# Starting the first expert picks inside the query-projection loop, with a remapped gather ring and four modulation columns moved later

A Trainium2 kernel in raw Bass, reviewed for correctness before it was run.

## The reference

~~~python
import jax, jax.numpy as jnp
from jax import lax
import numpy as np
D_MODEL = 1024
BATCH = 1
SEQ = 256
DEPTH = 2
HEAD_DIM = 64
BLOCK = 128
SWA_Q_HEADS = 8
SWA_KV_HEADS = 2
SWA_GROUP = SWA_Q_HEADS // SWA_KV_HEADS
SWA_WINDOW = 128
SB_HEADS = 8
ROPE_THETA = 10000.0
SWA_WIDTH = SWA_Q_HEADS * HEAD_DIM
SWA_KV_WIDTH = SWA_KV_HEADS * HEAD_DIM
SB_WIDTH = SB_HEADS * HEAD_DIM
N_BRANCHES = 2
OFF_K_SWA = SWA_WIDTH
OFF_V_SWA = OFF_K_SWA + SWA_KV_WIDTH
OFF_Q_SB = OFF_V_SWA + SWA_KV_WIDTH
OFF_K_SB = OFF_Q_SB + SB_WIDTH
OFF_V_SB = OFF_K_SB + SB_WIDTH
OFF_GATE_SWA = OFF_V_SB + SB_WIDTH
OFF_GATE_SB = OFF_GATE_SWA + D_MODEL
IN_COLS = OFF_GATE_SB + D_MODEL
IN_SPLITS = (OFF_K_SWA, OFF_V_SWA, OFF_Q_SB, OFF_K_SB, OFF_V_SB, OFF_GATE_SWA, OFF_GATE_SB)
PEER_HEADS = 8
PEER_NKEYS = 128
PEER_EXPERTS = PEER_NKEYS * PEER_NKEYS
PEER_TOPK = 16
PEER_QDIM = 256
PEER_HALF = PEER_QDIM // 2
PEER_CHUNK = 128
N_MOD = 6
NORM_EPS = 1e-6
NEG_INF = -1e30
kernel_name = "hybrid_swa_stickbreak_peer_adaln"
def rms_norm(x, g):
    x32 = x.astype(jnp.float32)
    y = x32 * lax.rsqrt(jnp.mean(x32 * x32, axis=-1, keepdims=True) + NORM_EPS)
    return (y * g.astype(jnp.float32)).astype(x.dtype)
def apply_rope(x, positions):
    dh = x.shape[-1]
    half = dh // 2
    inv_freq = jnp.power(ROPE_THETA, -jnp.arange(half, dtype=jnp.float32) * (2.0 / dh))
    ang = positions.astype(jnp.float32)[..., None] * inv_freq
    cos = jnp.cos(ang)[:, :, None, :]
    sin = jnp.sin(ang)[:, :, None, :]
    x32 = x.astype(jnp.float32)
    x1, x2 = x32[..., :half], x32[..., half:]
    return jnp.concatenate([x1 * cos - x2 * sin, x2 * cos + x1 * sin], axis=-1).astype(x.dtype)
def sliding_window_attention(q, k, v, sinks):
    B, S = q.shape[0], q.shape[1]
    nb = S // BLOCK
    qb = q.reshape(B, nb, BLOCK, SWA_KV_HEADS, SWA_GROUP, HEAD_DIM)
    def banded(t):
        tb = t.reshape(B, nb, BLOCK, SWA_KV_HEADS, HEAD_DIM)
        prev = jnp.pad(tb, ((0, 0), (1, 0), (0, 0), (0, 0), (0, 0)))[:, :-1]
        return jnp.concatenate([prev, tb], axis=2)
    kw, vw = banded(k), banded(v)
    scores = jnp.einsum('bnqhgd,bnkhd->bnhgqk', qb, kw).astype(jnp.float32) * (HEAD_DIM ** -0.5)
    qi = jnp.arange(BLOCK)[:, None] + BLOCK
    kj = jnp.arange(2 * BLOCK)[None, :]
    diff = qi - kj
    in_window = (diff >= 0) & (diff < SWA_WINDOW)
    key_abs = jnp.arange(nb)[:, None] * BLOCK - BLOCK + kj
    valid = in_window[None] & (key_abs >= 0)[:, None, :]
    scores = jnp.where(valid[None, :, None, None], scores, NEG_INF)
    sink = jnp.broadcast_to(
        sinks.astype(jnp.float32).reshape(1, 1, SWA_KV_HEADS, SWA_GROUP, 1, 1),
        scores.shape[:-1] + (1,))
    probs = jax.nn.softmax(jnp.concatenate([scores, sink], axis=-1), axis=-1)[..., :-1]
    out = jnp.einsum('bnhgqk,bnkhd->bnqhgd', probs.astype(v.dtype), vw)
    return out.reshape(B, S, SWA_WIDTH)
def stick_breaking_attention(q, k, v):
    B, S = q.shape[0], q.shape[1]
    nb = S // BLOCK
    qb = q.reshape(B, nb, BLOCK, SB_HEADS, HEAD_DIM).transpose(1, 0, 3, 2, 4)
    kt = k.transpose(0, 2, 1, 3)
    vt = v.transpose(0, 2, 1, 3)
    kpos = jnp.arange(S)
    def one_block(args):
        q_blk, blk = args
        z = jnp.einsum('bhqd,bhkd->bhqk', q_blk, kt).astype(jnp.float32) * (HEAD_DIM ** -0.5)
        qpos = blk * BLOCK + jnp.arange(BLOCK)
        strict = kpos[None, :] < qpos[:, None]
        log_1m = jnp.where(strict, jax.nn.log_sigmoid(-z), 0.0)
        between = lax.cumsum(log_1m, axis=3, reverse=True) - log_1m
        attn = jnp.where(strict, jnp.exp(jax.nn.log_sigmoid(z) + between), 0.0)
        return jnp.einsum('bhqk,bhkd->bhqd', attn.astype(vt.dtype), vt)
    out = lax.map(one_block, (qb, jnp.arange(nb)))
    return out.transpose(1, 0, 3, 2, 4).reshape(B, S, SB_WIDTH)
def peer_ffn(h, w_q, sub_keys, u, v):
    B, S, D = h.shape
    q = (h @ w_q).reshape(B, S, PEER_HEADS, 2, PEER_HALF)
    sk = jnp.einsum('bshpd,hpnd->bshpn', q, sub_keys).astype(jnp.float32)
    top_s, top_i = lax.top_k(sk, PEER_TOPK)
    n_cand = PEER_TOPK * PEER_TOPK
    cand_s = (top_s[..., 0, :, None] + top_s[..., 1, None, :]).reshape(B, S, PEER_HEADS, n_cand)
    cand_i = (top_i[..., 0, :, None] * PEER_NKEYS + top_i[..., 1, None, :]).reshape(B, S, PEER_HEADS, n_cand)
    best_s, best_pos = lax.top_k(cand_s, PEER_TOPK)
    expert_idx = jnp.take_along_axis(cand_i, best_pos, axis=-1)
    gates = jax.nn.softmax(best_s, axis=-1)
    n_sel = PEER_HEADS * PEER_TOPK
    nc = (B * S) // PEER_CHUNK
    h_c = h.reshape(nc, PEER_CHUNK, D)
    idx_c = expert_idx.reshape(nc, PEER_CHUNK, n_sel)
    g_c = gates.astype(h.dtype).reshape(nc, PEER_CHUNK, n_sel)
    def chunk(args):
        hc, ic, gc = args
        act = jax.nn.gelu(jnp.einsum('tkd,td->tk', jnp.take(u, ic, axis=0), hc), approximate=False)
        return jnp.einsum('tk,tkd->td', gc * act, jnp.take(v, ic, axis=0))
    return lax.map(chunk, (h_c, idx_c, g_c)).reshape(B, S, D)
def setup_inputs(seed: int = 0) -> dict:
    key = jax.random.key(seed)
    ks = jax.random.split(key, 20)
    f32 = jnp.float32
    d = D_MODEL
    x = jax.random.normal(ks[0], (BATCH, SEQ, d), f32)
    c = jax.random.normal(ks[1], (BATCH, d), f32)
    offsets = jax.random.randint(ks[2], (BATCH, 1), 0, 512, dtype=jnp.int32)
    positions = (offsets + jnp.arange(SEQ, dtype=jnp.int32)[None, :]).astype(jnp.int32)
    ada_w = jax.random.normal(ks[3], (DEPTH, d, N_MOD * d), f32) * d ** -0.5
    ada_b = jax.random.normal(ks[4], (DEPTH, N_MOD * d), f32) * 0.02
    norm1_g = 1.0 + 0.02 * jax.random.normal(ks[5], (DEPTH, d), f32)
    w_in = jax.random.normal(ks[6], (DEPTH, d, IN_COLS), f32) * d ** -0.5
    swa_sinks = jax.random.normal(ks[7], (DEPTH, SWA_Q_HEADS), f32) * 0.5
    w_branch_swa = jax.random.normal(ks[8], (DEPTH, SWA_WIDTH, d), f32) * SWA_WIDTH ** -0.5
    w_branch_sb = jax.random.normal(ks[9], (DEPTH, SB_WIDTH, d), f32) * SB_WIDTH ** -0.5
    w_out = jax.random.normal(ks[10], (DEPTH, d, d), f32) * d ** -0.5
    norm2_g = 1.0 + 0.02 * jax.random.normal(ks[11], (DEPTH, d), f32)
    peer_wq = jax.random.normal(ks[12], (DEPTH, d, PEER_HEADS * PEER_QDIM), f32) * d ** -0.5
    peer_subkeys = jax.random.normal(ks[13], (DEPTH, PEER_HEADS, 2, PEER_NKEYS, PEER_HALF), f32) * PEER_HALF ** -0.5
    peer_u = jax.random.normal(ks[14], (DEPTH, PEER_EXPERTS, d), f32) * d ** -0.5
    peer_v = jax.random.normal(ks[15], (DEPTH, PEER_EXPERTS, d), f32) * PEER_HEADS ** -0.5
    final_g = 1.0 + 0.02 * jax.random.normal(ks[16], (d,), f32)
    return {"x": x, "c": c, "positions": positions, "ada_w": ada_w, "ada_b": ada_b,
            "norm1_g": norm1_g, "w_in": w_in, "swa_sinks": swa_sinks,
            "w_branch_swa": w_branch_swa, "w_branch_sb": w_branch_sb, "w_out": w_out,
            "norm2_g": norm2_g, "peer_wq": peer_wq, "peer_subkeys": peer_subkeys,
            "peer_u": peer_u, "peer_v": peer_v, "final_g": final_g}
def reference(x, c, positions, ada_w, ada_b, norm1_g, w_in, swa_sinks, w_branch_swa, w_branch_sb,
              w_out, norm2_g, peer_wq, peer_subkeys, peer_u, peer_v, final_g):
    B, S = x.shape[0], x.shape[1]
    c_act = jax.nn.silu(c)
    for l in range(DEPTH):
        mod = c_act @ ada_w[l] + ada_b[l]
        shift1, scale1, gate1, shift2, scale2, gate2 = [m[:, None, :] for m in jnp.split(mod, N_MOD, axis=-1)]
        h = rms_norm(x, norm1_g[l]) * (1.0 + scale1) + shift1
        proj = h @ w_in[l]
        q_a, k_a, v_a, q_b, k_b, v_b, g_a, g_b = jnp.split(proj, IN_SPLITS, axis=-1)
        q_a = apply_rope(q_a.reshape(B, S, SWA_Q_HEADS, HEAD_DIM), positions)
        k_a = apply_rope(k_a.reshape(B, S, SWA_KV_HEADS, HEAD_DIM), positions)
        y_a = sliding_window_attention(q_a, k_a, v_a.reshape(B, S, SWA_KV_HEADS, HEAD_DIM), swa_sinks[l])
        y_b = stick_breaking_attention(q_b.reshape(B, S, SB_HEADS, HEAD_DIM),
                                       k_b.reshape(B, S, SB_HEADS, HEAD_DIM),
                                       v_b.reshape(B, S, SB_HEADS, HEAD_DIM))
        merged = (jax.nn.sigmoid(g_a) * (y_a @ w_branch_swa[l])
                  + jax.nn.sigmoid(g_b) * (y_b @ w_branch_sb[l]))
        x = x + gate1 * (merged @ w_out[l])
        h2 = rms_norm(x, norm2_g[l]) * (1.0 + scale2) + shift2
        x = x + gate2 * peer_ffn(h2, peer_wq[l], peer_subkeys[l], peer_u[l], peer_v[l])
    return rms_norm(x, final_g)
_drawn_inputs = setup_inputs
def setup_inputs(seed=0):
    import zlib
    import numpy as np
    out = dict(_drawn_inputs(seed))
    spreads = {}
    factors = {'swa_sinks': 5.8, 'final_g': 2.815}
    for name, (base, spread) in spreads.items():
        noise = np.random.default_rng([zlib.crc32(name.encode()), seed]).standard_normal(out[name].shape)
        drawn = base * np.exp(spread * noise) if base else spread * noise
        out[name] = __import__('jax').numpy.asarray(drawn.astype(out[name].dtype))
    for name, factor in factors.items():
        out[name] = (out[name] * factor).astype(out[name].dtype)
    return out
~~~

## The kernel before

This version passed the check below.

Parts that the change does not touch are left out, as marked.

~~~python
from contextlib import ExitStack
import numpy as np
import concourse.bass as bass
from concourse import mybir
F32 = mybir.dt.float32
F32R = mybir.dt.float32r
BF16 = mybir.dt.bfloat16
I32 = mybir.dt.int32
U32 = mybir.dt.uint32
ACT = mybir.ActivationFunctionType
ALU = mybir.AluOpType
AX = mybir.AxisListType
P = 128
D = 1024
KD = D // P
T = 256
TT = T // P
HD = 64
CH = KD * P
RAW = 4
W = 4
AHEAD = 3
POOL_LOW = 2
N_QA, N_V, N_QB, N_G, N_BR, N_OUT, N_WQ = 5, 5, 8, 16, 8, 8, 16
SPLITS = N_QA + N_V + N_QB + N_G + N_BR + N_OUT + N_WQ
N_ADA, N_ADA1 = 48, 16
N_ADA2 = N_ADA - N_ADA1
ADA_FIRST = (0, 1, 2, 3, 4, 7, 9)
ADA_HEADS = len(ADA_FIRST)
ADA_STEPS = tuple(range(24))
ADA_BR = (1, 3, 5)
ADA_OUT = ADA_HEADS + len(ADA_STEPS) + len(ADA_BR)
ADA_WQ = (0, 0, 4, 5, 10, 11)
TOPK_WQ = ((1, 0, 0), (2, 0, 1), (3, 0, 2), (3, 0, 3), (6, 1, 0), (7, 1, 1), (8, 1, 2), (9, 1, 3),
           (12, 2, 0), (12, 2, 1), (13, 2, 2), (13, 2, 3))
LOOK = 3
EXP_WQ = 6
SA = 4
AP = 2
AB = SA // AP
M_QA = 0
M_V = M_QA + N_QA
M_QB = M_V + N_V
M_G = M_QB + N_QB
M_BR = M_G + N_G
M_OUT = M_BR + N_BR
M_WQ = M_OUT + N_OUT
assert ADA_OUT + N_OUT + len(ADA_WQ) == N_ADA
assert N_QA == N_V and RAW == W and SPLITS % 2 == 0 and M_V % 2 == 1
E_QA = 0
E_V = E_QA + N_QA
E_QB = E_V + N_V
E_WQ = E_QB + N_QB + N_G
E_SK = E_WQ + N_WQ
EVACS = E_SK
assert EVACS % 2 == 0
HALF = 64
PAIRS = 8
SWA = 4
BLOCKS = ((0, P), (P, 384))
UNITS = 16
PICKS = 16
SLOTS = UNITS * PICKS
RING = 14
LATE = 6
RING_BIG = RING - LATE
DIAGS = 8
GROUP = 4
ROW = 2 * D
EXPERTS = 128 * 128
SHORT = [(n, n + 2) for n in range(SLOTS - PICKS, SLOTS - 2, 2)] + [(SLOTS - 2, SLOTS - 1), (SLOTS - 1, SLOTS)]
GROUP_OF = [(n, n + GROUP) for n in range(0, SLOTS - PICKS, GROUP)] + SHORT
GROUPS = len(GROUP_OF)
EARLY = SLOTS // TT + 16
C_ID, C_TRI, C_ROT = 0, 128, 256
C_SWB = 384
C_SBB = C_SWB + 384
C_ONE = C_SBB + 384
C_IOTA = C_ONE + P
C_MISC = C_IOTA + 128
NCONST = C_MISC + 4
B_QK = 0
B_VT = B_QK + 13 * T
B_GT = B_VT + TT * 640
B_Y = B_GT + 16 * T
B_MG = B_Y + KD * T
B_AT = B_MG + KD * T
RU = 8
B_SQ = B_GT
B_ADA0 = B_SQ + 8 * T
B_H = B_Y
HB = HALF * T
B_QP = RING_BIG * ROW
QP = 4
B_SKV = B_QP + QP * T
B_Q = B_SKV + 16 * 256
B_SUB = 2 * HB - 16 * P
B_RMS = B_SUB - T
B_ADA = B_RMS - SA * CH
K_CUT, K_VAL, K_CAND, K_CCUT, K_REC, K_BEST8, K_POS = 0, 128, 160, 416, 672, 736, 752
K_BEST = 768
K_RECS = K_BEST + 256
K_PRES = K_RECS + 64
K_EXP = K_PRES + 32
K_SUM = K_EXP + 256
Q_DIAG = B_Q
Q_IDX = Q_DIAG + DIAGS * P
Q_DOT = Q_IDX + SLOTS
Q_ACT = Q_DOT + SLOTS
Q_NEG = Q_ACT + SLOTS
B_TK = Q_NEG + UNITS
B_CACT = max(B_AT + RU * 4 * 384, B_TK + K_SUM + 32)
B_SMALL = B_CACT + D
assert B_SMALL + 184 <= B_ADA
assert B_MG + 14 * CH <= B_CACT and B_ADA0 + 2 * CH <= B_Y and B_CACT + D <= B_ADA and 2 * CH == ROW
B_YT0 = B_QP
B_YT1 = B_SKV
B_OUT0 = B_SKV + D
B_SQT = B_QP
NEG = -1e30
LOWEST = -3.0e38
# ... lines 122 to 124 left out
PI_DOWN = 3.1415925
ROUND = 12582912.0
def constants():
# ... lines 128 to 137 left out
    c[:, C_SWB + P:C_SWB + P + T] = np.where((diff >= 0) & (diff < 128), 0.0, NEG)
    before = np.where(a[:, None] < a[None, :], 0.0, NEG)
    c[:, C_SBB:C_SBB + P] = before
    c[:, C_SBB + T:C_SBB + 384] = before
    c[:, C_ONE:C_ONE + P] = 1.0
    c[:, C_IOTA:C_IOTA + P] = a[None, :]
# ... lines 144 to 149 left out
def build(nc, depth, consts, stream, ada, ada_pairs, subkeys, params, xT, cB, pos, final_g, pairs, outT):
    with ExitStack() as ctx:
        def sb(name, shape, dt=F32):
            return ctx.enter_context(nc.sbuf_tensor(name, shape, dt))
        def sem(name):
            return ctx.enter_context(nc.semaphore(name))
        big = sb("big", [P, 2 * HB])
        raw = sb("raw", [P, RAW, CH])
        with nc.sbuf_tensor("wsp", [P, W, 2, CH], F32R) as wsp, nc.sbuf_tensor("hs", [P, 2, KD * T], F32R) as hs:
# ... lines 159 to 166 left out
        acc = ctx.enter_context(nc.psum_tensor("acc", [P, 2, 512], F32))
        pg = ctx.enter_context(nc.psum_tensor("pg", [P, 2, 512], F32))
        yac = ctx.enter_context(nc.psum_tensor("yac", [P, 4, 512], F32))
# ... lines 170 to 180 left out
        vtok_ready = sem("vtok_ready")
        ada_free = sem("ada_free")
        hi_done = sem("hi_done")
        split_done = sem("split_done")
        chunk_done = sem("chunk_done")
        acc_free = sem("acc_free")
        pg_free = sem("pg_free")
# ... lines 188 to 216 left out
        index_done = sem("index_done")
        row_in = [sem(f"row_in{r}") for r in range(RING)]
        h2tok_done = sem("h2tok_done")
        dot_done = sem("dot_done")
        gelu_done = sem("gelu_done")
        weight_done = sem("weight_done")
        diag_done = sem("diag_done")
        slot_done = sem("slot_done")
        gexp_done = sem("gexp_done")
        y0tok_taken = sem("y0tok_taken")
# ... lines 227 to 254 left out
        sinks = par[:, 64:72]
        def adab(g, n=CH):
            return col(B_ADA + g * CH, n)
        def ada_first(a):
            return col(B_MG + a * CH if a < 14 else B_ADA0 + (a - 14) * CH, CH)
        def qk(c):
            return col(B_QK + c * T, T)
        def vtok(t):
            return col(B_VT + t * 640, 640)
        def att(u, b):
            return col(B_AT + (u * 4 + b) * 384, 384)
        def pair(p, b):
            return col(B_AT + ((p % (RU // 2)) * 4 + b) * 768, 768).rearrange("p (a c) -> p a c", a=2)
        def both(constant):
            return constant.unsqueeze(1).to_broadcast([P, 2, 384])
        def top(base, n):
            return col(B_TK + base, n)
        def row(L, n):
            r = n % RING
            if r < RING_BIG:
                return col(r * ROW, ROW)
            r -= RING_BIG
            return late[:, nth(L, SPLITS, SPLITS + r) % W if r < W else r, :]
        def diag(n):
            return col(Q_DIAG + n % DIAGS * P, P)
        class Steps:
            def __init__(self, eng, s):
                self.eng, self.s, self.n = eng, s, 0
            def mark(self, ins):
                self.n += 1
                ins.then_inc(self.s, 1)
            def join(self):
                self.eng.wait_ge(self.s, self.n)
            def link(self, ins):
                self.mark(ins)
                self.join()
            def clear(self):
                if self.n:
                    self.join()
                    self.eng.sem_clear(self.s)
                    self.n = 0
        def nth(L, per_layer, k, i=0, per=0):
            return L * per_layer + i * per + k
        def ada_columns(L):
            return N_ADA if L + 1 < depth else N_ADA2
        def split(L, m, part, lo, hi):
            return wsp[:, nth(L, SPLITS, m) % W, part, lo:hi]
        def rows_landed(eng, L, n):
            per_layer = len(range(n % RING, SLOTS, RING))
            eng.wait_ge(row_in[n % RING], nth(L, per_layer * 16, (n // RING + 1) * 16))
        def token_half(tensor, t, k0=0, k1=KD):
            return tensor.rearrange("p (k t) -> p k t", t=T)[:, k0:k1, t * P:(t + 1) * P]
        def raw_landed(eng, L, n, i=0):
            n = nth(L, SPLITS, n, i, 4)
            eng.wait_ge(landed[n % RAW], (n // RAW + 1) * 16)
        def act_high(act, L, m, i=0):
            raw_landed(act, L, m, i)
            act.wait_ge(chunk_done, nth(L, SPLITS, m + 1, i, 4))
            nc.scalar.activation(split(L, m, 0, 0, CH), raw[:, nth(L, SPLITS, m) % RAW, :],
                                 ACT.Copy).then_inc(hi_done, 1)
        def dve_low(dve, L, m, i=0):
            dve.wait_ge(hi_done, nth(L, SPLITS, m + 1, i, 4))
            nc.vector.tensor_tensor(split(L, m, 1, 0, CH), raw[:, nth(L, SPLITS, m) % RAW, :],
                                    split(L, m, 0, 0, CH).bitcast(F32),
                                    ALU.subtract).then_inc(split_done, 1)
        def chunk_split(pe, L, m, i=0):
            pe.wait_ge(split_done, nth(L, SPLITS, m + 1, i, 4))
        def chunk_used(eng, L, m, i=0):
            eng.wait_ge(chunk_done, nth(L, SPLITS, W + m + 1, i, 4))
        TERMS = ((0, 1), (1, 0), (0, 0))
        def product(pe, out, m, k0=0, k1=KD, L=None, source=None):
            mm = None
            for k in range(k0, k1):
                if source is not None:
                    pe.wait_ge(src_done, nth(L, 4 * KD, source * KD + k + 1))
                for n, (a, b) in enumerate(TERMS):
                    mm = pe.matmul(out, split(L, m, a, k * P, (k + 1) * P), hs[:, b, k * T:(k + 1) * T],
                                   start=(k == k0 and n == 0), stop=(k == k1 - 1 and n == 2))
# ... lines 333 to 335 left out
        def _(sp):
# ... lines 337 to 339 left out
            def load(n, L, i, per):
                n = nth(L, SPLITS, n, i, per)
                sp.dma_start(raw[:, n % RAW, :], stream[n, :, :]).then_inc(landed[n % RAW], 16)
            def load_next(L, n, i=0, per=4):
                sp.wait_ge(split_done, nth(L, SPLITS, n - RAW + 1, i, per))
                load(n, L, i, per)
            def load_first(k):
# ... lines 347 to 364 left out
            for L in range(depth):
                for n in range(RAW, SPLITS):
                    load_next(L, n)
                    if L and n == M_QB:
                        sp.dma_start(col(B_SUB, 2 * CH), subkeys[L, :, :]).then_inc(subkeys_in, 16)
                if L + 1 < depth:
                    load_next(L, SPLITS)
                    load_next(L, SPLITS + 1)
                    sp.wait_ge(topk_done, (L + 1) * UNITS)
                    sp.dma_start(par[:, :], params[L + 1, :, :]).then_inc(params_in, 16)
                    rows_landed(sp, L, SLOTS - 1)
                    load_next(L, SPLITS + 2)
                    load_next(L, SPLITS + 3)
            sp.wait_ge(out0_done, 1)
            sp.dma_start(outT[0, :, :], col(B_OUT0, KD * P)).then_inc(out_stored, 16)
# ... lines 380 to 385 left out
        def _(pe):
            pe.sem_inc(chunk_done, W)
            def ssq(norm):
                for k in range(KD):
# ... lines 390 to 393 left out
            def ssq_half(L, t):
                for k in range(KD):
                    if t == 0 and k == 0:
                        pe.wait_ge(sq0_done, L + 1)
                    elif t == 1 and k % 4 == 0:
                        pe.wait_ge(sq1_done, 2 * L + k // 4 + 1)
                    mm = pe.matmul(yac[:, 1, t * P:(t + 1) * P], ones, col(B_SQT + k * P, P),
                                   start=(k == 0), stop=(k == KD - 1))
                mm.then_inc(ssq_done if t == 1 else ssq0_done, 1)
            def turn(L, t, source):
                for k in range(KD):
                    if t == 0 and k == 0:
                        pe.wait_ge(y0tok_taken, L + 1)
                    elif t == 1 and k % 4 == 0:
                        pe.wait_ge(ytok_taken[k // 4], L + 1)
                    mm = pe.transpose(pg[:, k // 4, k % 4 * P:(k % 4 + 1) * P], col(source + k * P, P), ident)
# ... lines 410 to 413 left out
            def by_features(L, m, e, i=0, source=None):
                pe.wait_ge(acc_free, nth(L, EVACS, e + 1, i, 4))
                chunk_split(pe, L, m, i)
                product(pe, acc[:, e % 2, 0:T], m, L=L, source=source).then_inc(chunk_done, 1)
            def first_two(L, m, e, source):
                outs = [acc[:, (e + c) % 2, 0:T] for c in range(2)]
# ... lines 420 to 428 left out
                for c in range(2):
                    for k in range(KD):
                        if c == 0:
                            pe.wait_ge(src_done, nth(L, 4 * KD, source * KD + k + 1))
                        mm = pe.matmul(outs[c], split(L, m + c, 0, k * P, (k + 1) * P), hs[:, 1, k * T:(k + 1) * T],
                                       start=False, stop=(k == KD - 1))
                    mm.then_inc(chunk_done, 1)
            def rotate(L, n):
                c = n if n < 4 else 12
# ... lines 438 to 441 left out
            def v_by_tokens(L, j):
# ... lines 443 to 445 left out
                for t in range(TT):
# ... lines 447 to 454 left out
                    else:
                        mm.then_inc(chunk_done, 2)
            def v_transposed(L):
                pe.wait_ge(acc_free, nth(L, EVACS, E_V + 3))
# ... lines 459 to 479 left out
            def pair_middle(L, p):
                pe.wait_ge(d2_done, nth(L, PAIRS, p + 1))
                if p == 0:
                    pe.wait_ge(vtok_ready, nth(L, 1, 1))
                elif p <= SWA:
                    pe.wait_ge(a2_done, nth(L, PAIRS, p))
                else:
# ... lines 487 to 521 left out
            def head_subkeys(L, h):
# ... lines 523 to 533 left out
                mm.then_inc(sk_done, 1)
            def add_pick(L, n):
                t = n // (SLOTS // TT)
                pe.wait_ge(diag_done, nth(L, SLOTS, n + 1))
                for w in range(2):
                    mm = pe.matmul(yac[:, 2 * t + w, :], diag(n), row(L, n)[:, D + w * 512:D + (w + 1) * 512],
                                   start=(n % (SLOTS // TT) == 0), stop=(n % (SLOTS // TT) == SLOTS // TT - 1))
                    if n == SLOTS - 1 and w == 0:
                        mm.then_inc(half_done, 1)
                mm.then_inc(slot_done, 1)
            pe.wait_ge(con_in, 32)
            for L in range(depth):
# ... lines 546 to 567 left out
                for i in range(N_BR // 4):
                    for c in range(4):
                        chunk_split(pe, L, M_BR + c, i)
                        pe.wait_ge(pg_free, nth(L, N_BR + N_OUT, c + 1, i, 4))
                        first = None if c else 1
                        product(pe, pg[:, c % 2, 0:T], M_BR + c, 0, 4, L, first)
                        product(pe, pg[:, c % 2, T:2 * T], M_BR + c, 4, 8, L, first).then_inc(chunk_done, 1)
                for i in range(N_OUT // 4):
                    for c in range(4):
                        chunk_split(pe, L, M_OUT + c, i)
                        pe.wait_ge(pg_free, nth(L, N_BR + N_OUT, N_BR + c + 1, i, 4))
                        product(pe, pg[:, c % 2, 0:T], M_OUT + c, L=L,
                                source=None if c else 2).then_inc(chunk_done, 1)
                ssq(nth(L, 2, 2))
                first_two(L, M_WQ, E_WQ, 3)
                head_subkeys(L, 0)
                for c in range(2, N_WQ):
                    by_features(L, M_WQ + c, E_WQ + c)
                    if c >= 4 and c % 2 == 0:
                        head_subkeys(L, c // 2 - 1)
                    if c == 7:
                        h2_by_tokens(0)
                head_subkeys(L, 7)
                pe.wait_ge(acc_free, nth(L, EVACS, EVACS + 2))
                h2_by_tokens(1)
                for n in range(SLOTS):
                    add_pick(L, n)
                    if n == EARLY:
                        turn(L, 0, B_YT0)
                    if n == EARLY + 24:
                        ssq_half(L, 0)
                turn(L, 1, B_YT1)
                ssq_half(L, 1)
        @block.scalar
        def _(act):
            a = Steps(act, act_step)
            act.sem_inc(acc_free, 2)
            nc_act = nc.scalar
            def squares(k0, k1):
                for k in range(k0, k1):
                    nc_act.activation(col(B_SQ + k * T, T), x[:, k * T:(k + 1) * T], ACT.Square).then_inc(sq_done, 1)
            def root(norm):
                if norm % 2 == 0 or norm == 1:
                    act.preload_act_table(ACT.Sqrt)
# ... lines 612 to 620 left out
            def out_square(L, c):
                act.wait_ge(pg_free, nth(L, N_BR + N_OUT, 2 + N_BR + c + 1))
                squares(c, c + 1)
            def store(L, m, e, dst, i=0):
# ... lines 625 to 633 left out
            def pair_a1(L, p):
                act.wait_ge(d1_done, nth(L, PAIRS, p + 1))
                s = st[:, p % 4, :]
                if p < SWA:
                    for b, (lo, hi) in enumerate(BLOCKS):
                        for w in range(2):
                            n = 2 * b + w
# ... lines 641 to 662 left out
            def pick_exp(L, u):
# ... lines 664 to 666 left out
                act.preload_act_table(ACT.Gelu)
            def pick_gelu(L, g):
                act.wait_ge(dot_done, nth(L, GROUPS, g + 1))
                n, end = GROUP_OF[g]
                nc_act.activation(col(Q_ACT + n, end - n), col(Q_DOT + n, end - n),
                                  ACT.Gelu).then_inc(gelu_done, 1)
            def pick_diag(L, g):
                act.wait_ge(weight_done, nth(L, GROUPS, g + 1))
                for n in range(*GROUP_OF[g]):
                    if n >= DIAGS:
                        act.wait_ge(slot_done, nth(L, SLOTS, n - DIAGS + 1))
                    nc_act.activation(diag(n), ident, ACT.Copy, scale=col(Q_ACT + n)).then_inc(diag_done, 1)
            act.wait_ge(c_in, 16)
# ... lines 680 to 683 left out
            for L in range(depth):
# ... lines 685 to 736 left out
                for k in range(KD):
                    act.wait_ge(pg_free, nth(L, N_BR + N_OUT, 2 + k + 1))
                    nc_act.activation(hs[:, 0, k * T:(k + 1) * T], col(B_MG + k * T, T),
                                      ACT.Copy).then_inc(src_hi, 1)
                for c in range(N_OUT):
                    act_high(act, L, M_OUT + c + AHEAD)
                    if c:
                        out_square(L, c - 1)
                out_square(L, N_OUT - 1)
                root(nth(L, 2, 2))
                modulated(L, 1)
                a.clear()
                for c in range(N_WQ):
                    if M_WQ + c + AHEAD < SPLITS:
                        act_high(act, L, M_WQ + c + AHEAD)
                    store(L, M_WQ + c, E_WQ + c, col(B_QP + c % QP * T, T))
                    if c == 1:
                        store_subkeys(L, 0)
                    if c >= 4 and c % 2 == 0:
                        store_subkeys(L, c // 2 - 1)
                    if c == EXP_WQ:
                        pick_exp(L, 0)
                store_subkeys(L, 7)
                for g in range(GROUPS):
                    pick_gelu(L, g)
                    pick_diag(L, g)
                    if g == EARLY // GROUP - 2:
                        act.wait_ge(slot_done, nth(L, SLOTS, SLOTS // TT))
                        nc_act.activation(col(B_YT0, D), yac[:, 0:2, :], ACT.Copy).then_inc(y0tok_taken, 1)
                    if g == EARLY // GROUP + 4:
                        act.wait_ge(x0_taken, L + 1)
                        nc_act.activation(col(B_SQT, KD * P).rearrange("p (k t) -> p k t", t=P),
                                          token_half(x[:, :], 0), ACT.Square).then_inc(sq0_done, 1)
                    if L + 1 < depth and GROUP_OF[g][1] == SLOTS - 6:
                        act.wait_ge(slot_done, nth(L, SLOTS, SLOTS - 8))
                        act_high(act, L + 1, 0)
                        act_high(act, L + 1, 1)
                    if g == EARLY // GROUP + 8:
                        act.preload_act_table(ACT.Sqrt)
                        act.wait_ge(ssq0_done, L + 1)
                        nc_act.activation(rms[:, 0:P], yac[:, 1, 0:P], ACT.Sqrt, bias=eps,
                                          scale=1.0 / D).then_inc(rms0_done, 1)
                    if g % 4 == 0 and g // 4 + 1 < UNITS:
                        pick_exp(L, g // 4 + 1)
                act.preload_act_table(ACT.Sqrt)
                act.wait_ge(half_done, L + 1)
                nc_act.activation(col(B_YT1, D // 2), yac[:, 2, :], ACT.Copy).then_inc(ytok_taken[0], 1)
                for w in range(2):
                    act.wait_ge(x1_taken, 2 * L + w + 1)
                    nc_act.activation(col(B_SQT + w * 4 * P, 4 * P).rearrange("p (k t) -> p k t", t=P),
                                      token_half(x[:, :], 1, 4 * w, 4 * w + 4), ACT.Square).then_inc(sq1_done, 1)
                a.clear()
            root(2 * depth + 1)
        @block.vector
        def _(dve):
# ... lines 792 to 829 left out
            def ada_column(w, out):
                return v.tensor_tensor_reduce(w, w, cact, 1.0, 0.0, ALU.mult, ALU.add, out)
            def ada_next(L, a):
                if a >= ada_columns(L):
                    return
                dve.wait_ge(ada_in[a // AP % AB], nth(L, N_ADA // SA * 16, (a // SA + 1) * 16))
                out = mod[:, N_ADA1 + a:N_ADA1 + a + 1] if a < N_ADA2 else modn[:, a - N_ADA2:a - N_ADA2 + 1]
                ada_column(adab(a % SA), out).then_inc(ada_free, 1)
            def rope(L, n):
                c = n if n < 4 else 12
# ... lines 840 to 844 left out
            def pair_d1(L, p):
                dve.wait_ge(sc_done, nth(L, PAIRS, p + 1))
                z, s = pg[:, :, 0:384], st[:, p % 4, :]
                if p < SWA:
                    d.link(v.scalar_tensor_tensor(pair(p, 0), z, HD ** -0.5, both(con[:, C_SWB:C_SWB + 384]),
                                                  ALU.mult, ALU.add))
                    for b, (lo, hi) in enumerate(BLOCKS):
                        d.mark(v.tensor_reduce(s[:, 2 * b:2 * b + 2], pair(p, 0)[:, :, lo:hi], AX.X, ALU.max))
                    d.join()
                    v.scalar_tensor_tensor(s[:, 4:8].rearrange("p (b a) -> p b a", a=2),
                                           s[:, 0:4].rearrange("p (b a) -> p b a", a=2), -1.0,
                                           nsinks[:, 2 * p:2 * p + 2].unsqueeze(1).to_broadcast([P, 2, 2]),
                                           ALU.mult, ALU.min).then_inc(d1_done, 1)
                else:
                    v.scalar_tensor_tensor(pair(p, 0), z, HD ** -0.5, both(con[:, C_SBB:C_SBB + 384]),
                                           ALU.mult, ALU.add).then_inc(d1_done, 1)
            def pair_d2(L, p):
                dve.wait_ge(a1_done, nth(L, PAIRS, p + 1))
                s = st[:, p % 4, :]
                if p < SWA:
                    d.link(v.tensor_tensor(s[:, 16:20], s[:, 8:12], s[:, 12:16], ALU.add))
                    d.link(v.reciprocal(s[:, 20:24], s[:, 16:20]))
                    for b, (lo, hi) in enumerate(BLOCKS):
                        w = pair(p, 1)[:, :, lo:hi]
                        ins = v.tensor_tensor(w, w, s[:, 20 + 2 * b:22 + 2 * b].unsqueeze(2).to_broadcast(
                            [P, 2, hi - lo]), ALU.mult)
                    ins.then_inc(d2_done, 1)
                else:
                    v.scalar_tensor_tensor(pair(p, 3), pair(p, 0), 0.0, pair(p, 1), ALU.max,
                                           ALU.add).then_inc(d2_done, 1)
            def pair_d3(L, p):
                dve.wait_ge(b_done, nth(L, PAIRS, p + 1))
                v.tensor_tensor(pair(p, 3), pair(p, 0), yac[:, 0:2, 0:384], ALU.subtract).then_inc(d3_done, 1)
            def pair_out(L, p):
                dve.wait_ge(av_done, nth(L, PAIRS, p + 1))
                v.tensor_copy(col(B_Y + p * T, T), yac[:, 2 + p % 2, 0:T]).then_inc(y_taken, 1)
            def top16(values, cut, best, index):
                d.link(v.max(best[:, 0:8], values))
                d.mark(v.max_index(index[:, 0:8], best[:, 0:8], values))
# ... lines 884 to 936 left out
            def add_half(t, k):
                xc = x[:, k * T + t * P:k * T + (t + 1) * P]
                return v.scalar_tensor_tensor(xc, pg[:, k // 4, k % 4 * P:(k % 4 + 1) * P],
                                              mod[:, 40 + k:41 + k], xc, ALU.mult, ALU.add)
            def pick_dots(L, g):
                for n in range(*GROUP_OF[g]):
                    t = n // (SLOTS // TT)
                    if n % (SLOTS // TT) == 0:
                        dve.wait_ge(h2tok_done, nth(L, TT, t + 1))
                    rows_landed(dve, L, n)
# ... lines 947 to 949 left out
                ins.then_inc(dot_done, 1)
            def unit_gates(L, u):
                dve.wait_ge(gexp_done, nth(L, UNITS, u + 1))
                d.link(v.reciprocal(top(K_SUM + 16 + u, 1), top(K_SUM + u, 1)))
                d.link(v.tensor_scalar(top(K_EXP + 16 * u, 16), top(K_EXP + 16 * u, 16), top(K_SUM + 16 + u, 1), None,
                                       ALU.mult))
            def pick_weights(L, g):
                dve.wait_ge(gelu_done, nth(L, GROUPS, g + 1))
                n, end = GROUP_OF[g]
                a = col(Q_ACT + n, end - n)
                v.tensor_tensor(a, a, top(K_EXP + n, end - n), ALU.mult).then_inc(weight_done, 1)
# ... lines 961 to 971 left out
            d.link(v.tensor_tensor(cang, cang, turns, ALU.add))
            v.tensor_scalar(cang, cang, PI_DOWN, -PI_DOWN, ALU.min, ALU.max)
            v.tensor_scalar(ang, ang, PI_DOWN, -PI_DOWN, ALU.min, ALU.max).then_inc(angle_done, 1)
            d.clear()
            dve.wait_ge(cact_ready, 1)
# ... lines 977 to 986 left out
            for L in range(depth):
# ... lines 988 to 993 left out
                for m in range(M_QB):
# ... lines 995 to 997 left out
                    if m in ADA_FIRST:
                        ada_next(L, ADA_FIRST.index(m))
                dve.wait_ge(vT_done, nth(L, 1, 1))
                v.tensor_copy(col(B_VT, TT * 640).rearrange("p (t f) -> p t f", t=TT)[:, :, 0:P],
# ... lines 1002 to 1004 left out
                for s in range(N_QB + N_G):
# ... lines 1006 to 1012 left out
                    if s in ADA_STEPS:
                        ada_next(L, ADA_HEADS + ADA_STEPS.index(s))
                    if s % 2 == 0 and 0 <= (s - 2) // 2 < PAIRS:
                        pair_d2(L, (s - 2) // 2)
                source_low(L, 1, B_Y)
                dve.wait_ge(acc_free, nth(L, EVACS, E_WQ + 2))
                dve.wait_ge(ada_free, nth(L, N_ADA, 24))
                d.link(v.tensor_tensor(mod[:, N_ADA1:40], mod[:, N_ADA1:40], par[:, N_ADA1:40], ALU.add))
                d.link(v.scalar_tensor_tensor(gs[:, KD:2 * KD], mod[:, 32:40], 1.0, par[:, 56:64],
                                              ALU.add, ALU.mult))
                d.clear()
                for i in range(N_BR // 4):
                    for c in range(4):
                        dve_low(dve, L, M_BR + c + AHEAD, i)
                        if 4 * i + c in ADA_BR:
                            ada_next(L, ADA_HEADS + len(ADA_STEPS) + ADA_BR.index(4 * i + c))
                        chunk_used(dve, L, M_BR + c, i)
                        dve.wait_ge(sig_done, nth(L, N_BR, c + 1, i, 4))
# ... lines 1031 to 1033 left out
                        d.link(v.tensor_tensor(gb, gb, pg[:, c % 2, T:2 * T], ALU.mult))
                        v.tensor_tensor(big[:, bass.ds(nth(i, 4 * T, B_MG + c * T), T)], ga, gb,
                                        ALU.add).then_inc(pg_free, 1)
                    d.clear()
                source_low(L, 2, B_MG)
                for c in range(N_OUT):
                    dve_low(dve, L, M_OUT + c + AHEAD)
                    ada_next(L, ADA_OUT + c)
                    chunk_used(dve, L, M_OUT + c)
                    xc = x[:, c * T:(c + 1) * T]
                    v.scalar_tensor_tensor(xc, pg[:, c % 2, 0:T], mod[:, 16 + c:17 + c],
                                           xc, ALU.mult, ALU.add).then_inc(pg_free, 1)
                source(L, 3, 1)
                for c in range(N_WQ):
                    if M_WQ + c + AHEAD < SPLITS:
                        dve_low(dve, L, M_WQ + c + AHEAD)
                    for n, step in enumerate(ADA_WQ):
                        if step == c:
                            ada_next(L, N_ADA - len(ADA_WQ) + n)
                    for step, u, part in TOPK_WQ:
                        if step == c:
                            if part == 0:
                                scores_in(L, u)
                            topk_part(L, u, part)
                dve.wait_ge(ada_free, nth(L, N_ADA, ada_columns(L)))
                d.link(v.tensor_tensor(mod[:, 40:48], mod[:, 40:48], par[:, 40:48], ALU.add))
                d.clear()
                for u in range(UNITS):
                    unit_gates(L, u)
                    for q, g in enumerate(g for g in range(GROUPS) if GROUP_OF[g][0] // PICKS == u):
                        pick_dots(L, g)
                        if u + LOOK < UNITS:
                            if q == 0 and u + LOOK < 8:
                                scores_in(L, u + LOOK)
                            topk_part(L, u + LOOK, q)
                        pick_weights(L, g)
                        if g == EARLY // GROUP + 2:
                            dve.wait_ge(y0T_done, L + 1)
                            for k in range(KD):
                                ins = add_half(0, k)
                            ins.then_inc(x0_taken, 1)
                        if g == EARLY // GROUP + 10:
                            dve.wait_ge(rms0_done, L + 1)
                            d.link(v.reciprocal(rms[:, 0:P], rms[:, 0:P]))
                            if L + 1 == depth:
                                dve.wait_ge(gain_in, 16)
                                final_half(0, B_OUT0, out0_done)
                        if L + 1 < depth:
                            if GROUP_OF[g] == SHORT[0]:
                                next_mods(L + 1)
                            if GROUP_OF[g][1] == SLOTS - 4:
                                dve_low(dve, L + 1, 0)
                                dve_low(dve, L + 1, 1)
                    d.clear()
                dve.wait_ge(slot_done, nth(L, SLOTS, SLOTS))
                v.tensor_copy(col(B_YT1 + D // 2, D // 2), yac[:, 3, :]).then_inc(ytok_taken[1], 1)
                for w in range(2):
                    dve.wait_ge(yT_done, nth(L, 2, w + 1))
                    for k in range(4 * w, 4 * w + 4):
                        ins = add_half(1, k)
                    ins.then_inc(x1_taken, 1)
                d.clear()
            inverse(2 * depth + 1)
            final_half(1, B_H, xn_done)
        @block.gpsimd
        def _(pool):
            g = nc.gpsimd
            for L in range(depth):
                def load_ada(a):
                    n = L * N_ADA + a
                    if n >= SA:
                        pool.wait_ge(ada_free, n - SA + AP)
                    pool.dma_start(adab(a % SA, AP * CH), ada_pairs[n // AP, :, :]).then_inc(
                        ada_in[a // AP % AB], 16)
                if L == 0:
                    pool.wait_ge(first_ada_in[KD - 1], 32)
                for a in range(0, ada_columns(L), AP):
                    load_ada(a)
                def gather(n):
                    if RING_BIG <= n < RING_BIG + W:
                        pool.wait_ge(chunk_done, (L + 1) * SPLITS + n - RING_BIG + 1)
                    if n == RING_BIG + W:
                        pool.wait_ge(h2tok_done, L * TT + TT)
                    if n >= RING:
                        pool.wait_ge(slot_done, L * SLOTS + n - RING + 1)
                    g.indirect_dma_start(row(L, n), None, pairs,
                                         bass.IndirectOffsetOnAxis(ap=col(Q_IDX + n).bitcast(U32), axis=0)).then_inc(
                        row_in[n % RING], 16)
                for n in range(SLOTS):
                    if n % PICKS == 0:
                        pool.wait_ge(index_done, L * UNITS + n // PICKS + 1)
                    gather(n)
def to_stream(w):
    depth, rows, cols = w.shape
    assert rows == D
    return w.reshape(depth, KD, P, cols // P, P).transpose(0, 3, 2, 1, 4).reshape(depth, cols // P, P, CH)
def kernel(x, c, positions, ada_w, ada_b, norm1_g, w_in, swa_sinks, w_branch_swa, w_branch_sb,
           w_out, norm2_g, peer_wq, peer_subkeys, peer_u, peer_v, final_g):
    import concourse.bacc as bacc
    from concourse.bass_utils import run_bass_kernel_spmd as run
    arr = np.asarray
    x, c, positions = arr(x), arr(c), arr(positions)
    w_in, ada_w, ada_b = arr(w_in), arr(ada_w), arr(ada_b)
    depth = w_in.shape[0]
    f32 = np.float32
    heads = np.arange(8).reshape(2, 4).T.ravel()
# ... lines 1140 to 1153 left out
    sub = np.ascontiguousarray(sub.reshape(depth, 2, P, CH).transpose(0, 2, 1, 3)).reshape(depth, P, 2 * CH)
    ada = np.ascontiguousarray(ada_w.reshape(depth, D, N_ADA, P).transpose(0, 2, 3, 1).reshape(-1, P, CH))
    whole = np.zeros((depth * SPLITS, P, CH), f32)
    stream = whole.reshape(depth, SPLITS, P, CH)
    branch = np.concatenate([arr(w_branch_swa)[:, swa_cols], arr(w_branch_sb)], 1)
    for m, w in ((M_QA, w_in[:, :, order]), (M_QB, w_in[:, :, both]), (M_G, w_in[:, :, gates]), (M_BR, branch),
# ... lines 1160 to 1178 left out
    aps = [nc.dram_tensor(k, v.shape, mybir.dt.from_np(v.dtype), kind="ExternalInput").ap()
           for k, v in arrays.items()]
    out = nc.dram_tensor("outT", (TT, P, KD * P), F32, kind="ExternalOutput").ap()
# ... lines 1182 to 1185 left out
~~~

## The change

The change starts the PEER expert work before the query projection ends. The first two groups of four picks run their dots, GELU, diagonal scaling and accumulation between projection steps 8 and 13, so their row buffers free early and gathers can run ahead. A table `SLOT_OF`/`USES` replaces `n % RING`, so the first order in which ring slots are reused follows the order in which they become free. Four next-layer modulation columns move from the projection loop to unit 13 to make room on the vector engine.

~~~diff
--- before.py
+++ after.py
@@ -29,11 +29,17 @@
 ADA_HEADS = len(ADA_FIRST)
 ADA_STEPS = tuple(range(24))
 ADA_BR = (1, 3, 5)
 ADA_OUT = ADA_HEADS + len(ADA_STEPS) + len(ADA_BR)
-ADA_WQ = (0, 0, 4, 5, 10, 11)
-TOPK_WQ = ((1, 0, 0), (2, 0, 1), (3, 0, 2), (3, 0, 3), (6, 1, 0), (7, 1, 1), (8, 1, 2), (9, 1, 3),
-           (12, 2, 0), (12, 2, 1), (13, 2, 2), (13, 2, 3))
+ADA_WQ = (0, 0)
+ADA_UNIT = 13
+TOPK_WQ = ((1, 0, 0), (1, 0, 1), (2, 0, 2), (2, 0, 3), (4, 1, 0), (4, 1, 1), (5, 1, 2), (6, 1, 3),
+           (9, 2, 0), (9, 2, 1), (11, 2, 2), (11, 2, 3))
+DOTS_WQ = (8, 10)
+GATES_WQ = (9, 11)
+GELU_WQ = (9, 11)
+DIAG_WQ = (10, 12)
+PICKS_WQ = (11, 13)
 LOOK = 3
 EXP_WQ = 6
 SA = 4
 AP = 2
@@ -44,9 +50,9 @@
 M_G = M_QB + N_QB
 M_BR = M_G + N_G
 M_OUT = M_BR + N_BR
 M_WQ = M_OUT + N_OUT
-assert ADA_OUT + N_OUT + len(ADA_WQ) == N_ADA
+assert ADA_OUT + N_OUT + len(ADA_WQ) + 4 == N_ADA
 assert N_QA == N_V and RAW == W and SPLITS % 2 == 0 and M_V % 2 == 1
 E_QA = 0
 E_V = E_QA + N_QA
 E_QB = E_V + N_V
@@ -63,8 +69,13 @@
 SLOTS = UNITS * PICKS
 RING = 14
 LATE = 6
 RING_BIG = RING - LATE
+CYCLE = [0, 1, 2, 3, 8, 9, 4, 5, 6, 7, 10, 11, 12, 13]
+SLOT_OF = list(range(RING_BIG)) + [r for n, r in sorted(
+    (RING_BIG + CYCLE.index(r) + RING * t - (min(t, 4) if r in (8, 9) else 0), r)
+    for r in range(RING) for t in range(SLOTS // RING + 2))][:SLOTS - RING_BIG]
+USES = [[n for n in range(SLOTS) if SLOT_OF[n] == r] for r in range(RING)]
 DIAGS = 8
 GROUP = 4
 ROW = 2 * D
 EXPERTS = 128 * 128
@@ -269,9 +280,9 @@
             return constant.unsqueeze(1).to_broadcast([P, 2, 384])
         def top(base, n):
             return col(B_TK + base, n)
         def row(L, n):
-            r = n % RING
+            r = SLOT_OF[n]
             if r < RING_BIG:
                 return col(r * ROW, ROW)
             r -= RING_BIG
             return late[:, nth(L, SPLITS, SPLITS + r) % W if r < W else r, :]
@@ -299,10 +310,10 @@
             return N_ADA if L + 1 < depth else N_ADA2
         def split(L, m, part, lo, hi):
             return wsp[:, nth(L, SPLITS, m) % W, part, lo:hi]
         def rows_landed(eng, L, n):
-            per_layer = len(range(n % RING, SLOTS, RING))
-            eng.wait_ge(row_in[n % RING], nth(L, per_layer * 16, (n // RING + 1) * 16))
+            uses = USES[SLOT_OF[n]]
+            eng.wait_ge(row_in[SLOT_OF[n]], nth(L, len(uses) * 16, (uses.index(n) + 1) * 16))
         def token_half(tensor, t, k0=0, k1=KD):
             return tensor.rearrange("p (k t) -> p k t", t=T)[:, k0:k1, t * P:(t + 1) * P]
         def raw_landed(eng, L, n, i=0):
             n = nth(L, SPLITS, n, i, 4)
@@ -586,12 +597,16 @@
                     if c >= 4 and c % 2 == 0:
                         head_subkeys(L, c // 2 - 1)
                     if c == 7:
                         h2_by_tokens(0)
+                    for g, step in enumerate(PICKS_WQ):
+                        if step == c:
+                            for n in range(*GROUP_OF[g]):
+                                add_pick(L, n)
                 head_subkeys(L, 7)
                 pe.wait_ge(acc_free, nth(L, EVACS, EVACS + 2))
                 h2_by_tokens(1)
-                for n in range(SLOTS):
+                for n in range(GROUP_OF[len(PICKS_WQ)][0], SLOTS):
                     add_pick(L, n)
                     if n == EARLY:
                         turn(L, 0, B_YT0)
                     if n == EARLY + 24:
@@ -755,21 +770,28 @@
                     if c >= 4 and c % 2 == 0:
                         store_subkeys(L, c // 2 - 1)
                     if c == EXP_WQ:
                         pick_exp(L, 0)
+                    for g, step in enumerate(GELU_WQ):
+                        if step == c:
+                            pick_gelu(L, g)
+                    for g, step in enumerate(DIAG_WQ):
+                        if step == c:
+                            pick_diag(L, g)
                 store_subkeys(L, 7)
                 for g in range(GROUPS):
-                    pick_gelu(L, g)
-                    pick_diag(L, g)
+                    if g >= len(DIAG_WQ):
+                        pick_gelu(L, g)
+                        pick_diag(L, g)
                     if g == EARLY // GROUP - 2:
                         act.wait_ge(slot_done, nth(L, SLOTS, SLOTS // TT))
                         nc_act.activation(col(B_YT0, D), yac[:, 0:2, :], ACT.Copy).then_inc(y0tok_taken, 1)
                     if g == EARLY // GROUP + 4:
                         act.wait_ge(x0_taken, L + 1)
                         nc_act.activation(col(B_SQT, KD * P).rearrange("p (k t) -> p k t", t=P),
                                           token_half(x[:, :], 0), ACT.Square).then_inc(sq0_done, 1)
                     if L + 1 < depth and GROUP_OF[g][1] == SLOTS - 6:
-                        act.wait_ge(slot_done, nth(L, SLOTS, SLOTS - 8))
+                        act.wait_ge(slot_done, nth(L, SLOTS, max(USES[RING_BIG][-1], USES[RING_BIG + 1][-1]) + 1))
                         act_high(act, L + 1, 0)
                         act_high(act, L + 1, 1)
                     if g == EARLY // GROUP + 8:
                         act.preload_act_table(ACT.Sqrt)
@@ -1048,26 +1070,37 @@
                     if M_WQ + c + AHEAD < SPLITS:
                         dve_low(dve, L, M_WQ + c + AHEAD)
                     for n, step in enumerate(ADA_WQ):
                         if step == c:
-                            ada_next(L, N_ADA - len(ADA_WQ) + n)
+                            ada_next(L, ADA_OUT + N_OUT + n)
+                    if c == DOTS_WQ[0]:
+                        unit_gates(L, 0)
+                    for g, step in enumerate(DOTS_WQ):
+                        if step == c:
+                            pick_dots(L, g)
+                    for g, step in enumerate(GATES_WQ):
+                        if step == c:
+                            pick_weights(L, g)
                     for step, u, part in TOPK_WQ:
                         if step == c:
                             if part == 0:
                                 scores_in(L, u)
                             topk_part(L, u, part)
-                dve.wait_ge(ada_free, nth(L, N_ADA, ada_columns(L)))
+                dve.wait_ge(ada_free, nth(L, N_ADA, N_ADA2))
                 d.link(v.tensor_tensor(mod[:, 40:48], mod[:, 40:48], par[:, 40:48], ALU.add))
                 d.clear()
                 for u in range(UNITS):
-                    unit_gates(L, u)
+                    if u:
+                        unit_gates(L, u)
                     for q, g in enumerate(g for g in range(GROUPS) if GROUP_OF[g][0] // PICKS == u):
-                        pick_dots(L, g)
+                        if g >= len(DOTS_WQ):
+                            pick_dots(L, g)
                         if u + LOOK < UNITS:
                             if q == 0 and u + LOOK < 8:
                                 scores_in(L, u + LOOK)
                             topk_part(L, u + LOOK, q)
-                        pick_weights(L, g)
+                        if g >= len(GATES_WQ):
+                            pick_weights(L, g)
                         if g == EARLY // GROUP + 2:
                             dve.wait_ge(y0T_done, L + 1)
                             for k in range(KD):
                                 ins = add_half(0, k)
@@ -1078,9 +1111,12 @@
                             if L + 1 == depth:
                                 dve.wait_ge(gain_in, 16)
                                 final_half(0, B_OUT0, out0_done)
                         if L + 1 < depth:
+                            if u == ADA_UNIT:
+                                ada_next(L, N_ADA - 4 + q)
                             if GROUP_OF[g] == SHORT[0]:
+                                dve.wait_ge(ada_free, nth(L, N_ADA, N_ADA))
                                 next_mods(L + 1)
                             if GROUP_OF[g][1] == SLOTS - 4:
                                 dve_low(dve, L + 1, 0)
                                 dve_low(dve, L + 1, 1)
@@ -1109,17 +1145,19 @@
                     pool.wait_ge(first_ada_in[KD - 1], 32)
                 for a in range(0, ada_columns(L), AP):
                     load_ada(a)
                 def gather(n):
-                    if RING_BIG <= n < RING_BIG + W:
-                        pool.wait_ge(chunk_done, (L + 1) * SPLITS + n - RING_BIG + 1)
-                    if n == RING_BIG + W:
+                    r = SLOT_OF[n]
+                    before = USES[r].index(n) - 1
+                    if before >= 0:
+                        pool.wait_ge(slot_done, L * SLOTS + USES[r][before] + 1)
+                    elif RING_BIG <= r < RING_BIG + W:
+                        pool.wait_ge(chunk_done, (L + 1) * SPLITS + r - RING_BIG + 1)
+                    elif r >= RING_BIG + W:
                         pool.wait_ge(h2tok_done, L * TT + TT)
-                    if n >= RING:
-                        pool.wait_ge(slot_done, L * SLOTS + n - RING + 1)
                     g.indirect_dma_start(row(L, n), None, pairs,
                                          bass.IndirectOffsetOnAxis(ap=col(Q_IDX + n).bitcast(U32), axis=0)).then_inc(
-                        row_in[n % RING], 16)
+                        row_in[SLOT_OF[n]], 16)
                 for n in range(SLOTS):
                     if n % PICKS == 0:
                         pool.wait_ge(index_done, L * UNITS + n // PICKS + 1)
                     gather(n)
~~~

## The check

The check is the build for the chip, then a run in the instruction-level simulator with its race detector on. The run must end, and the outputs must be finite and agree with the reference within bounds. The ways it can end:

A. it passes
B. a data race: two accesses to the same memory (SBUF, PSUM or DRAM) that nothing orders, a PSUM bank conflict among them
C. a semaphore race: a wait that different increments can meet, or an increment or clear that is not ordered with a wait and can change what the wait sees
D. deadlock or hang: instructions wait on each other for ever, whether the build finds the cycle, the simulator stops, or the run times out
E. NaN or inf turns up in an output or on the way
F. wrong values: finite, but they differ from the reference by more than the check allows
G. a read of memory that was never written or still holds another tile's data, or an access out of bounds
H. the build refuses the kernel: no space, an operand or instruction that the hardware rules do not allow, or a check of the builder such as low-precision accumulation
I. the chip stops the program with an error

## The review, before the run

**PSUM accumulation across projection steps (least trusted).** `add_pick` now opens the tile-0 accumulation in `yac[:, 0:2]` at PE step 11 and continues it at step 13. `head_subkeys(5)`, `(6)` and `(7)` run after that opening. Their output bank is in omitted, unchanged lines. By the Trainium skill's PSUM page, a starting matmul clears the written bits of its whole bank in the quadrants it writes. On a chip, a head landing in bank 0 or 1 would therefore silently lose picks 0..3 or 0..7.

The visible code points away from that but does not prove it. `acc` is taken by `by_features`. One two-bank tensor must hold tile-0 h2 from step 7. Bank pair 2/3 or `pg` remains free for the heads. Before the change any bank of `yac` was safe, so the earlier pass proves nothing here.

**Deadlock, engine by engine.**
- DVE step 8: `unit_gates(L, 0)` needs `pick_exp` (ACT step 6). `pick_dots(0)` needs `h2_by_tokens(0)` (PE step 7) and gathers 0..3, which need only `index_done` from DVE step 2.
- ACT step 9: gelu 0 follows the step 8 dots. DVE step 9: `dve_low(12)` needs `act_high(12)`, first in ACT step 9, and then weights 0.
- ACT step 10: diag 0 needs those weights. PE step 11 adds picks 0..3.
- Group 1 repeats this: dots 10, gelu 11, weights 11, diag 12, PE 13.
- The earlier top-k steps also close: `scores_in(1)` at DVE step 4 needs `store_subkeys(1)` at ACT step 4, which needs PE step 4, whose split came from DVE step 1.
- No cycle found.

**Ring map.** Picks 0..7 use slots 0..7. Each later block of 14 is a permutation of all slots. Picks 8..21 use 0,1,2,3,8,9,4,5,6,7,10,11,12,13. From block 4 the order is 0,8,1,9,2,3,4,5,6,7,10..13. The tail is 246→0, 247→8, 248→1, 249→9, 250..255→2..7.

The shortest reuse distance is 8, so the earlier pick is always in an earlier group. `rows_landed` and `gather` use the same `USES` counts, 16 per DMA and the same total per layer.

**Gather guards.** Reuse waits for `USES[r][before] + 1` on `slot_done`, which follows that pick's dot and accumulation. First uses of slots 8..11 wait for chunks 62..65, the previous owners of those `wsp` slots. Slots 12 and 13 wait for both h2 transposes, the last readers of `hs`. Pool order agrees: 12 and 13 need PE steps 12 and 13, and 14..17 need picks 4..7.

**Next layer's split.** `act_high(L + 1, 0)` and `(L + 1, 1)` overwrite slots 8 and 9, last used by 247 and 249. The wait becomes `slot_done` 250. ACT has already issued diagonals 248 and 249, so PE can reach 250. Slots 10..13 end at 242..245, earlier than before.

**Modulation columns.** 34+8+2+4 = 48. `load_ada(46)` needs `ada_free` 44, reached after step 0, so Pool reaches the gathers. Columns 44..47 sit in the four `adab` slots until unit 13, which has exactly four groups. The layer-1 reload needs 46, so slots 0 and 1 are consumed first. `mod[:, 40:48]` needs columns 24..31, so `N_ADA2` is enough. `next_mods` has a new wait for all 48. The last layer has 32 columns and skips the rest.

**Memory.** `Q_DIAG` to `B_TK` (21504..24720) is disjoint from `B_QP`, `B_SKV` and rows 0..7, and `B_CACT` starts at 25088. Diagonals 0..7 need no wait within a layer, and the previous layer's users are long finished.

**Tables and numerics.** `pick_exp` preloads Gelu before step 9. Accumulation order is unchanged, and the start flag is still only at picks 0 and 128. The PE tail starts at `GROUP_OF[2][0]` = 8, so no pick is repeated or lost.

Every visible suspicion closes. The omitted bank choice remains.

A 77%, B 4%, C 2%, D 4%, E 1%, F 9%, G 1%, H 1%, I 1%.
Forecast: A.

## The result

The version passed the check. It also gave the right result on a Trainium2 chip.

## An earlier try

An earlier version of this change deadlocked:

~~~text
DeadlockException: Deadlock detected!
simulate(): machine quiescent with 52 timeline(s) still parked — deadlock:
  core 0 I-10755: parked on SemWait { wait: SyncWait { sync_type: semaphore, id: 175, ant_name: Some("gelu_done"), wait_mode: sem_ge_imm, wait_value: Some(66), wait_reg: None }, receive_overhead_ns: 7 }
  core 0 I-10757: parked on DeviceAcquire { device: Engine { engine: DVE, component: WAIT_STAGE }, role: OTHER, parts: DeviceParts { mask: 65535, mode: 0 } }
  core 0 I-10759: parked on DeviceAcquire { device: Engine { engine: DVE, component: WAIT_STAGE }, role: OTHER, parts: DeviceParts { mask: 65535, mode: 0 } }
  core 0 I-10761: parked on DeviceAcquire { device: Engine { engine: DVE, component: WAIT_STAGE }, role: OTHER, parts: DeviceParts { mask: 65535, mode: 0 } }
  core 0 I-10763: parked on DeviceAcquire { device: Engine { engine: DVE, component: WAIT_STAGE }, role: OTHER, parts: DeviceParts { mask: 65535, mode: 0 } }
  core 0 I-10765: parked on DeviceAcquire { device: Engine { engine: DVE, component: WAIT_STAGE }, role: OTHER, parts: DeviceParts { mask: 65535, mode: 0 } }
[cut]
~~~

From that version to this one:

~~~diff
--- before.py
+++ after.py
@@ -65,19 +65,21 @@
 SWA = 4
 BLOCKS = ((0, P), (P, 384))
 UNITS = 16
 PICKS = 16
 SLOTS = UNITS * PICKS
 RING = 14
 LATE = 6
 RING_BIG = RING - LATE
 CYCLE = [0, 1, 2, 3, 8, 9, 4, 5, 6, 7, 10, 11, 12, 13]
-SLOT_OF = list(range(RING_BIG)) + [CYCLE[n % RING] for n in range(SLOTS - RING_BIG)]
+SLOT_OF = list(range(RING_BIG)) + [r for n, r in sorted(
+    (RING_BIG + CYCLE.index(r) + RING * t - (min(t, 4) if r in (8, 9) else 0), r)
+    for r in range(RING) for t in range(SLOTS // RING + 2))][:SLOTS - RING_BIG]
 USES = [[n for n in range(SLOTS) if SLOT_OF[n] == r] for r in range(RING)]
 DIAGS = 8
 GROUP = 4
 ROW = 2 * D
 EXPERTS = 128 * 128
 SHORT = [(n, n + 2) for n in range(SLOTS - PICKS, SLOTS - 2, 2)] + [(SLOTS - 2, SLOTS - 1), (SLOTS - 1, SLOTS)]
 GROUP_OF = [(n, n + GROUP) for n in range(0, SLOTS - PICKS, GROUP)] + SHORT
 GROUPS = len(GROUP_OF)
 EARLY = SLOTS // TT + 16
~~~

## Which parts matter

Each of these was run through the same check:

- the change without its part at lines 759 to 1052 (from `store_subkeys(L, 7)`) of the kernel before: deadlocked ("DeadlockException: Deadlock detected! / simulate(): machine quiescent with 54 timeline(s) still parked — deadlock: /   core 0 I-12885: parked on SemWait { wait: SyncWait { sync_type: semaphore, id: 123, ant_name: Some("ada_free"), wait_mode: sem_ge_imm, wait_value: Some(44), wait_reg: None }, receive_overhead_ns: 8 }")
- the change without its part at lines 1069 to 1121 (from `pick_weights(L, g)`) of the kernel before: failed with a data race ("RaceCondition: Single-core race (core 0) / WRITE(big) without proper synchronization with prior op READ(big) which is Activation instruction #232, but this WRITE is only synchronized with Activation instructions through #229. / Prior Instruction I-6572 : ACT Activation wait:S[weight_done]>=2 out=[dt.float32@big_set+22016:[[32768, 128], [1, 128]]] in=[dt.float32@con_set:[[1412, 128], [1, 128]], 0, dt.float32@big_set+23044:[[32768, 128], [1, 1]], 0] func=ActivationFunctionType.Copy  update:S[diag_done]++1")

## Why

**The next layer's split against the last picks.** ACT writes chunks 0 and 1 of layer `L + 1` into the `wsp` memory that holds ring slots 8 and 9. It may do so only after the last picks in those slots. The wait is `act.wait_ge(slot_done, nth(L, SLOTS, max(USES[RING_BIG][-1], USES[RING_BIG + 1][-1]) + 1))`. It sits in the group that ends at 250, which is (248, 250), group 64. In ACT's order it follows `pick_diag` of that group and precedes `pick_gelu` of group 65.

In the earlier try, `CYCLE[n % RING]` gives picks 246..255 the slots 0,1,2,3,8,9,4,5,6,7. Slots 8 and 9 are then last used by picks 250 and 251, and the wait asks for 252. PE cannot count past 250, because diagonals 250 and 251 come from ACT after this wait. ACT therefore waits for work that only ACT can release. The tool's line fits: `gelu_done` at 66 is layer 0, group 65, where DVE sits in `pick_weights`.

The `sorted` form moves slots 8 and 9 forward by one key per trip, up to four. The tail becomes 246→0, 247→8, 248→1, 249→9. The wait is 250, and diagonals 248 and 249 are already issued. Only `SLOT_OF` differs between the two versions, so this comparison decides the point.

**Modulation columns.** By the end of the `N_OUT` loop of layer 0, DVE has consumed 7 + 24 + 3 + 8 = 42 columns. Pool issues `load_ada(46)` only at `ada_free` 44, and before any gather. The new `ada_next(L, ADA_OUT + N_OUT + n)` consumes 42 and 43 at step 0, which gives 44.

With the part from line 759 to 1052 left out, the old index `N_ADA - len(ADA_WQ) + n` asks for column 46 at step 0 with the count at 42. DVE waits for a load that Pool holds behind 44, and Pool waits for columns that DVE reaches only later. The tool shows that 44.

A related slip, not run: keeping `ada_columns(L)` in the wait before the unit loop. In layer 0 it would ask for 48 where only 44 can have been counted, since columns 44..47 come in unit 13 of that loop.

**No second pass over the early groups.** `if g >= len(GATES_WQ)` keeps `pick_weights` from multiplying `Q_ACT` 0..7 twice. The run without lines 1069 to 1121 drops it. The prior read reported there writes `big_set+22016`, which is `diag(4)` (21504 + 512). It reads `big_set+23044`, which is `Q_ACT` + 4.

The only DVE code printed above that writes that word at that point is a repeated `pick_weights(L, 1)`. Its wait on `gelu_done` is long met and says nothing about ACT's diagonal reads at step 12. The writing instruction is not printed, so this is deduced from the addresses. The same part also holds the gather guards and the unit 13 columns. The race came first and does not test them.

**Gathers.** Each reuse waits on `USES[r][before] + 1`, and `rows_landed` counts from the same table. Both the guard and the count follow the remapped order. A guard left at `n - RING + 1` would wait for pick `n - RING`, which need not be the slot's previous user. That slip was not run alone.

**Not settled.** The PSUM bank that `head_subkeys` writes is in lines left out. The pass and the right chip result show that the open tile-0 sum in `yac[:, 0:2]` survives, but not by which bank choice. No run shows whether the kernel got faster.

## On a chip

The version gave the right result on a Trainium2 chip, so for that run correctness is not left open. The PSUM page of the Trainium skill says that a first matmul of one group clearing another group's written bits raises no error, so the comparison with the reference is what speaks for the early sum in `yac`. Nothing shown gives the chip's timing.

## The review in hindsight

The forecast was right. Two of its counted steps meet the failing runs. The first was "The wait becomes `slot_done` 250. ACT has already issued diagonals 248 and 249, so PE can reach 250", which is the place where the earlier try stopped at 252. The second was "`load_ada(46)` needs `ada_free` 44, reached after step 0", which is the number in the deadlock with a part left out.

The review put its least trust in the bank of `head_subkeys`, which lies in lines left out, so its remaining doubt there was fair.

One real gap: "no pick is repeated or lost" was argued only from the PE tail. The matching guards on ACT (`g >= len(DIAG_WQ)`) and DVE (`g >= len(DOTS_WQ)`, `g >= len(GATES_WQ)`) were not named. The race with lines 1069 to 1121 left out points, by its addresses, to the DVE guard on `pick_weights`, since that step rewrites its operand in place.

## What to carry to other kernels

When a ring's slot order changes, recompute the last user of every slot whose memory passes to another purpose. Then check that the engine waiting for that user has already issued everything the user needs from it, directly or through other engines. When work moves out of a loop, check on every engine that the loop skips what was moved: an in-place step done twice can race with a reader that its wait does not cover. When columns of a prefetched stream move, compare the consumer's count at each request with the count the loader needs before issuing that load.
